# A change to a kernel

A Trainium2 kernel in Tile. Each change is traced through the code before it is run; then its result is given, and at the end why.

## The inputs

From the reference program:

~~~python
D_MODEL = 2048
BATCH = 1
SEQ = 1024
DEPTH = 1
DEC_BATCH = 1
DEC_SEQ = 256
PAST_LEN = 128
GRID_W = 64
NA_HEADS = 8
NA_HEAD_DIM = 128
NA_WIDTH = NA_HEADS * NA_HEAD_DIM
NA_WIN_ROWS = 8
NA_WIN_COLS = 16
ML_HEADS = 4
ML_HEAD_DIM = 256
ML_WIDTH = ML_HEADS * ML_HEAD_DIM
ML_CHUNK = 64
ML_CONV_W = 5
MIX_WIDTH = NA_WIDTH + ML_WIDTH
N_GATE_COLS = 2 * 2 * ML_HEADS
PROJ_COLS = 4 * NA_WIDTH + 5 * ML_WIDTH + N_GATE_COLS
RMS_EPS = 1e-6
kernel_name = 'hymba_na2d_mlstm_bidir_encoder'
_drawn_inputs = setup_inputs
def setup_inputs(seed: int = 0) -> dict:
    key = jax.random.key(seed)
    ks = jax.random.split(key, 12)
    nrm = jax.random.normal
    x_prompt = nrm(ks[0], (BATCH, SEQ, D_MODEL), jnp.float32)
    x_sample = nrm(ks[1], (DEC_BATCH, DEC_SEQ, D_MODEL), jnp.float32)
    ln_w = 1.0 + 0.02 * nrm(ks[2], (DEPTH, D_MODEL), jnp.float32)
    w_in = nrm(ks[3], (DEPTH, D_MODEL, PROJ_COLS), jnp.float32) * (D_MODEL ** -0.5)
    na_rpb = 0.1 * nrm(ks[4], (DEPTH, NA_HEADS, 2 * NA_WIN_ROWS - 1, 2 * NA_WIN_COLS - 1), jnp.float32)
    ml_conv_w = nrm(ks[5], (DEPTH, ML_CONV_W, 2 * ML_WIDTH), jnp.float32) * (ML_CONV_W ** -0.5)
    ml_conv_b = 0.02 * nrm(ks[6], (DEPTH, 2 * ML_WIDTH), jnp.float32)
    ig_b = 0.1 * nrm(ks[7], (DEPTH, 2, 1, ML_HEADS), jnp.float32)
    fg_b = jnp.linspace(3.0, 6.0, ML_HEADS, dtype=jnp.float32)[None, None, None, :] + 0.1 * nrm(ks[8], (DEPTH, 2, 1, ML_HEADS), jnp.float32)
    ml_gate_b = jnp.concatenate([ig_b, fg_b], axis=2)
    ml_norm_w = 1.0 + 0.02 * nrm(ks[9], (DEPTH, ML_WIDTH), jnp.float32)
    w_out = nrm(ks[10], (DEPTH, MIX_WIDTH, D_MODEL), jnp.float32) * (MIX_WIDTH ** -0.5)
    final_norm_w = 1.0 + 0.02 * nrm(ks[11], (D_MODEL,), jnp.float32)
    return {'x_prompt': x_prompt, 'x_sample': x_sample, 'ln_w': ln_w, 'w_in': w_in, 'na_rpb': na_rpb,
            'ml_conv_w': ml_conv_w, 'ml_conv_b': ml_conv_b, 'ml_gate_b': ml_gate_b, 'ml_norm_w': ml_norm_w,
            'w_out': w_out, 'final_norm_w': final_norm_w}
def setup_inputs(seed=0):
    import zlib
    import numpy as np
    out = dict(_drawn_inputs(seed))
    spreads = {}
    factors = {'ln_w': 6.038, 'na_rpb': 7.48, 'ml_conv_b': 8.0, 'ml_norm_w': 8.0, 'final_norm_w': 2.903}
    for name, (base, spread) in spreads.items():
        noise = np.random.default_rng([zlib.crc32(name.encode()), seed]).standard_normal(out[name].shape)
        drawn = base * np.exp(spread * noise) if base else spread * noise
        out[name] = __import__('jax').numpy.asarray(drawn.astype(out[name].dtype))
    for name, factor in factors.items():
        out[name] = (out[name] * factor).astype(out[name].dtype)
    return out
~~~

## The kernel

This version passes the check below. Parts that the changes do not touch are left out, as marked.

~~~python
from contextlib import ExitStack
from itertools import chain
import concourse.bass as bass
import concourse.tile as tile
from concourse import mybir
from concourse.masks import make_identity
from concourse._compat import with_exitstack
F32 = mybir.dt.float32
F32R = mybir.dt.float32r
AF = mybir.ActivationFunctionType
ALU = mybir.AluOpType
P = 128
D = 2048
# ... lines 14 to 16 left out
TT = TS + TP
GA, GB = 768, 512
GSZ, GOF = (GA, GB), (0, GA)
NA_H, ML_H = 8, 4
EPS = 1e-6
NEG = -1.0e30
# ... lines 23 to 35 left out
QT0, KT0, GT0, QK0, OT0, ZT0 = 0, 8, 16, 24, 40, 48
SECOND = (
    GT0 + 0, QK0 + 8, GT0 + 2, QK0 + 0, KT0 + 0, QK0 + 2, GT0 + 4, QK0 + 10, KT0 + 2, QK0 + 4, GT0 + 6, QK0 + 12, KT0 + 4, OT0 + 0, QK0 + 6, ZT0 + 0, QK0 + 14, KT0 + 6, QT0 + 4, QT0 + 6,
)
LATE = (2, 4, 6)
SUMS = (6, 5, 7, 3)
@with_exitstack
def kernel_body(
    ctx: ExitStack,
    tc: tile.TileContext,
    xT: bass.AP,
    xtok: bass.AP,
    w_in: bass.AP,
    w_g: bass.AP,
    w_vg: bass.AP,
    w_o: bass.AP,
    lnw: bass.AP,
    rpb_tab: bass.AP,
    conv_w: bass.AP,
    conv_b: bass.AP,
    gate_b: bass.AP,
    mlnw: bass.AP,
    fnw: bass.AP,
    y: bass.AP,
):
    nc = tc.nc
# ... lines 62 to 82 stand in the diff
    vS = {u: dram.tile([TT, 512], F32, tag=f"vS{u}", name=f"vS{u}") for u in range(NU)}
# ... lines 84 to 99 left out
    def tri(t, cm, base, fill_true):
# ... lines 101 to 123 left out
        raw = wa.tile([P, 1024], F32, tag="ra", name=f"xq{g}_{i}", bufs=NRA)
# ... lines 125 to 133 left out
        for _ in x_stats_steps(g, dgs):
            pass
    def x_stats_steps(g, dgs):
# ... lines 137 to 143 stand in the diff
                with tc.issue_after(last_split["ins"]) if g == 0 else ExitStack():
# ... lines 145 to 240 left out
    r_ctx, a_ctx = ExitStack(), ExitStack()
    xr = r_ctx.enter_context(tc.tile_pool(name="xr", bufs=1, side="right"))
    xa = a_ctx.enter_context(tc.tile_pool(name="xa", bufs=1))
    wa = a_ctx.enter_context(tc.tile_pool(name="wa", bufs=2))
# ... lines 245 to 257 left out
    def mm_c(o, w, x, first, last):
        for m, (a_, b_) in enumerate(((0, 0), (0, 1), (1, 0))):
            PE.matmul(o, w(a_), x(b_), start=first and m == 0, stop=last and m == 2)
    def pc(name):
        return wa.tile([P, GA], F32, tag="pc", name=name, bufs=NPC)
# ... lines 263 to 269 stand in the diff
            if (g_, kk) not in xg:
# ... lines 271 to 274 left out
        def load(kk, h):
            if kk == 7:
                r = pc(f"xr{kk}_{h}")
            elif h == 0:
# ... lines 279 to 301 left out
        idle = pc("idle")[:, :HALF].bitcast(F32R)
# ... lines 303 to 306 left out
            wr = wa.tile([P, 1024], F32, tag="ra", name=f"fr{kk}", bufs=NRA)
# ... lines 308 to 326 left out
            t12 = wa.tile([P, 2, HALF], F32R, tag="pc", name=f"fx{kk}", bufs=NPC)
# ... lines 328 to 398 left out
    def finish_a(n1, Cn):
        nm = f"A{n1}"
        for j in range(2):
            if n1 >= NCH:
                break
            if QK0 <= n1 < OT0:
                ct = n1 - QK0 + j
                DM.dma_start(qb[ct], Cn[j][:, GA - 4 :])
                cv = pc(f"{nm}cv{j}")
                yield from conv_taps(cv, Cn[j], ct, GA - 2, 2)
                hi = wa.tile([P, GA], F32R, tag="pc", name=f"{nm}ch{j}", bufs=NPC)
                store_conv(ct, cv, hi, Cn[j], ((0, GA - 2, 0),))
            else:
                if n1 < GT0:
                    store_qk(
                        n1 + j, Cn[j],
                        lambda dt: wa.tile([P, GA], dt, tag="pc", name=f"{nm}s{j}_{dt}", bufs=NPC),
# ... lines 416 to 421 left out
                elif n1 >= GT0:
                    th = pc(f"{nm}th{j}")
# ... lines 424 to 431 left out
        if n1 >= NCH:
            yield
# ... lines 434 to 440 stand in the diff
                    vo = wa.tile([P, GA], F32R, tag="pc", name=f"{nm}vo{tt}", bufs=NPC)
                    vo = vo[:, :512].rearrange("p (a d) -> p a d", a=2)
                else:
                    vo = wa.tile([P, 2, 256], F32R, tag="vo", name=f"{nm}vo{tt}", bufs=1)
# ... lines 445 to 451 stand in the diff
            a, b = raw[:, 0:272], raw[:, 272:544]
            ab = raw[:, 544:816]
            G.tensor_tensor(ab, a, b, op=ALU.add)
            for i, z, src, scale in ((1, 0, a, None), (2, 0, b, None), (3, 1, ab, None), (7, 1, a, -1.0)):
                t = wa.tile([P, GA], F32R, tag="pc", name=f"vgs{kk}{i}", bufs=NPC)
                t = t[:, :544].rearrange("p (h c) -> p h c", h=2)
                last_split["ins"] = split(t[:, 0], t[:, 1], src, scale).ins
                for tt in range(3):
                    for m, (xi, wi) in enumerate(((0, 0), (0, 1), (1, 0))):
                        PE.matmul(
                            banks[z, tt], xop(i, kk, xi)[:, tt * P : (tt + 1) * P], t[:, wi],
# ... lines 463 to 465 left out
                if i in (2, 7):
                    next(bg, None)
        for _ in bg:
            pass
        with tc.high_priority():
# ... lines 471 to 477 stand in the diff
                    vo = wa.tile([P, 2, 256], F32R, tag="vo", name=f"vgo{k}", bufs=1)
                store_v(0, k * P, vo, banks[z, tt][:, :256], rc)
                V.scalar_tensor_tensor(
# ... lines 481 to 487 stand in the diff
        Cn, C = [], []
        def results(j):
            Cn.append(pc(f"{nm}c{j}"))
# ... lines 491 to 495 left out
        def fold(i):
            if i == 1:
                evicted = S.copy(C[0], bk[1])
                if first:
                    with tc.issue_after(evicted.ins), tc.issue_after(last_split["ins"]):
                        next(bg, None)
            elif i == 6:
                plus(1, 0, 6)
            elif i == 7:
# ... lines 505 to 510 left out
            elif i == 2:
                plus(0, 0, 2)
                scaled(0)
            elif i == 3:
                plus(1, 1, 3)
                scaled(1)
        for r in range(4):
            if r == 2 and hook is not None:
                hook()
# ... lines 520 to 523 left out
            raw = wa.tile([P, 1024], F32, tag="ra", name=f"{nm}r{r}", bufs=NRA)
# ... lines 525 to 527 left out
                t = wa.tile([P, 256], F32, tag="wt", name=f"{nm}t{r}{i}", bufs=NWT)
# ... lines 529 to 531 left out
            for i in order:
# ... lines 533 to 554 left out
                elif i in (5, 4, 2) or first and r == 2:
                    with tc.issue_after(last_split["ins"]) if pinned else ExitStack():
                        next(bg, None)
        if first:
            return chain(bg, finish_a(n1, Cn))
        for _ in bg:
# ... lines 561 to 563 left out
    next(opening)
# ... lines 565 to 573 left out
    order = [OT0 + 2, OT0 + 4]
    rest = [KT0, OT0, *range(KT0 + 2, QK0, 2), *range(OT0 + 2, NCH, 2)]
    rest[rest.index(OT0 + 2)], rest[rest.index(OT0 + 4)] = QT0 + 4, QT0 + 6
    for i in range(NU):
        order += [QK0 + 2 * i, NCH + 2 * i, *rest[2 * i : 2 * i + 2]]
    order[3:6] = [KT0, OT0, NCH]
    pools = []
    def second_pools():
        r_ctx.close()
        for name, bufs in (("wb", 2), ("xp0", 1)):
            pools.append(ctx.enter_context(tc.tile_pool(name=name, bufs=bufs, side="right")))
    bg = opening
    for i, n1 in enumerate(order):
# ... lines 587 to 595 stand in the diff
        if k == 8:
            x_rstd(1)
    for _ in bg:
        pass
    a_ctx.close()
    wb, xp0 = pools
    late = ctx.enter_context(tc.tile_pool(name="late", bufs=1))
    mask_f, mask_b = (
        tri(late.tile([P, P], F32, tag=n, name=n), cm, 0, (0.0, NEG))
        for n, cm in (("mask_f", -1), ("mask_b", 1))
    )
    xp1 = ctx.enter_context(tc.tile_pool(name="xp1", bufs=1))
    def po(name):
        return wb.tile([P, 520], F32, tag="po", name=name, bufs=NPO)
# ... lines 610 to 624 left out
    def conv_b(o, ct):
        cv = po(f"pcv{ct}")
        yield from conv_taps(cv, o, ct, 516, 0)
        hi = wb.tile([P, 520], F32R, tag="po", name=f"pch{ct}", bufs=NPO)
# ... lines 629 to 635 stand in the diff
            for f_ in range(2):
                for q in range(2):
                    xs = X.get(8 * f_ + 2 * r + q)
                    c = (2 * f_ + q) * P
                    first, last = r + f_ + q == 0, r == 3 and f_ == 1 and q == 1
                    for j, passes in enumerate((FORTH, FORTH[::-1])):
                        for m, (wi, xi) in enumerate(passes):
                            PE.matmul(
                                pb[j], t[j][:, wi, c : c + P], xs[xi],
                                start=first and m == 0, stop=last and m == 2,
                            )
        out = []
        for j in range(2):
            o = po(f"pco{n1}_{j}")
            if QK0 <= n1 < OT0:
# ... lines 651 to 654 left out
                out_scaled(
                    o[:, 4:].rearrange("p (s c) -> p s c", s=2)[:, :, :256],
                    pb[j].rearrange("p (s c) -> p s c", s=2),
# ... lines 658 to 663 left out
            out_scaled(o, pb[j], rbs[1], n1)
            if n1 < GT0:
                store_qk(
                    n1 + j, o,
                    lambda dt: wb.tile([P, 520], dt, tag="po", name=f"ps{n1}_{j}_{dt}", bufs=NPO),
                    PARTS_B,
                )
            elif not late:
                DM.dma_start(pT[n1 + j][:, GA:], o)
            out.append(o)
        return out
    def late_gate(ch, X):
        held = []
# ... lines 677 to 679 left out
        for j, z_ in enumerate(proj_pair(ZT0 + ch, X, True)):
            k = 8 + ch + j
            th = po(f"lt{k}")[:, :GB]
# ... lines 683 to 685 left out
            held.append(z_)
# ... lines 687 to 692 left out
    def proj_v(u, X):
        gates = u == NA_H // 2
# ... lines 695 to 703 stand in the diff
            rawv = raw.rearrange("p (j f q c) -> p f q j c", j=2, f=2, q=2)
            graw = None
            for f_ in range(2):
                t = wb.tile([P, 1088], F32R, tag="wsp", name=f"wsv_{u}_{r}_{f_}", bufs=4)
                t = t[:, : 4 * w].rearrange("p (h c) -> p h c", h=2)
                if gates and graw is None:
                    graw = po(f"wg{r}")[:, :64].rearrange("p (f q c) -> p f q c", f=2, q=2)
# ... lines 711 to 720 left out
                for tt in range(nt):
                    for q in range(2):
                        first, last = r + f_ + q == 0, r == 3 and f_ == 1 and q == 1
                        xh, xl = X.get(8 * f_ + 2 * r + q)
                        for m, (xs, wi) in enumerate(((xh, 0), (xh, 1), (xl, 0))):
                            PE.matmul(
                                outs[tt],
                                xs[:, tt * P : (tt + 1) * P],
                                t[:, wi, q * w : (q + 1) * w],
                                start=first and m == 0 and (gates or tt % 2 == 0),
# ... lines 731 to 733 left out
        for tt in range(nt):
            o = wb.tile([P, 520], F32R, tag="po", name=f"vo{u}_{tt}", bufs=NPO)
            o = o[:, :512].rearrange("p (a d) -> p a d", a=2)
            store_v(u, GA + tt * P, o, outs[tt][:, :256], rc[:, tt : tt + 1])
            if gates:
                V.scalar_tensor_tensor(
                    gt[:, GA // P + tt, :], outs[tt][:, 256:272], rc[:, tt : tt + 1], gb_sb,
# ... lines 741 to 748 left out
    def na_tile(tag, shape, name, bufs, dt=F32):
        return ap.tile(shape, dt, tag=tag, name=name, bufs=bufs)
    def na_bias(nm, nkeys, h, boff):
        bt = na_tile("nbt", [P, NAK], f"{nm}bt", 2)[:, :nkeys]
# ... lines 753 to 759 stand in the diff
        sm = na_tile("sm", [P, 4], f"{nm}sm", 4)
        V.tensor_tensor_reduce(
            st, b[:, :nkeys], bt, -1.0, 3.0e38, ALU.add, ALU.min, sm[:, 0:1],
        )
        S.activation(st, st, AF.Exp, bias=sm[:, 0:1], scale=-1.0, accum_out=sm[:, 2:3])
        V.reciprocal(sm[:, 3:4], sm[:, 2:3])
# ... lines 766 to 772 stand in the diff
        bv = b[:, : n * P].rearrange("p (k q) -> p k q", q=P)
        S.copy(dst[0], bv)
        V.tensor_tensor(dst[1], bv, f(dst[0]), op=ALU.subtract)
    def na_sample(h):
        nm = f"nas{h}"
        qk = [na_tile("nq", [P, 2, TS], f"{nm}{n}", 2, F32R) for n in "qk"]
        for t, src in zip(qk, (qS[h], kS[h])):
            DM.dma_start(f(t), src[:, :, TP:])
        yield
        st = [
# ... lines 783 to 797 left out
        for t in range(2):
            na_transpose(
                f"{nm}_{t}", st[t], (0, 1),
                [
                    pt[:, z, :512].rearrange("p (s q) -> p s q", s=2)[:, :, t * P : (t + 1) * P]
                    for z in range(2)
# ... lines 804 to 810 stand in the diff
                    b[:, :TS], v[:, c, a_], pt[:, b_, c * TS : (c + 1) * TS],
# ... lines 812 to 818 left out
    def na_prompt(h):
        nm = f"nap{h}"
# ... lines 821 to 828 left out
        def block(c4):
            n2 = f"{nm}_{c4}"
            k = hd["k"]
            kc = KC0[c4]
            q = na_tile("nq", [P, 2, TS], f"{n2}q", 2, F32R)
# ... lines 834 to 838 left out
            if c4 == 0 or BKIND[c4] != BKIND[c4 - 1]:
                hd["bt"] = [
                    na_bias(f"{n2}_{rh}", NAK, h, (BKIND[c4] * 2 + rh) * NAK) for rh in range(2)
                ]
            st = [
                na_softmax(
                    f"{n2}_{rh}",
# ... lines 846 to 852 left out
            v = na_tile("nv", [P, 4, 2, P], f"{n2}v", NV, F32R)
# ... lines 854 to 858 left out
            pt = na_tile("npt", [P, 2, 768], f"{n2}pt", 2, F32R)
            for rh in range(2):
                na_transpose(
                    f"{n2}_{rh}", st[rh], ((1, 2, 0), (0, 1, 2))[rh],
                    [
                        pt[:, z].rearrange("p (s r q) -> p s r q", r=2, q=P)[:, :, rh, :]
                        for z in range(2)
# ... lines 866 to 872 stand in the diff
                for a_, b_ in ((0, 0), (0, 1), (1, 0)):
# ... lines 874 to 889 left out
            osum = na_tile("nst", [P, NAK], f"{n2}os", 4)[:, :256]
# ... lines 891 to 904 left out
    def ml_tris():
        t = xs2.tile([P, 512], F32, tag="gm", name="tris", bufs=2)
        return [
            tri(t[:, i * P : (i + 1) * P], cm, base, (1.0, 0.0))
            for i, (cm, base) in enumerate(((-1, 0), (1, 0), (1, -1), (-1, -1)))
        ]
    def ml_gates(sq, tris):
        nt, t0 = (2, 8) if sq == "s" else (8, 0)
        T = nt * P
        nm = f"mg{sq}"
        ig = gt[:, t0 : t0 + nt, 0:8]
        fg = gt[:, t0 : t0 + nt, 8:16]
        def sm(name):
            return late.tile([P, nt, 8], F32, tag=f"{nm}{name}", name=f"{nm}{name}")
        bd, bo, em = (sm(n) for n in ("bd", "bo", "em"))
        tmp = xs2.tile([P, 512], F32, tag="gm", name=f"{nm}tmp", bufs=2)
        lf, e, PL, EX, tot, mc, a1, mF = (
            tmp[:, i * nt * 8 : (i + 1) * nt * 8].rearrange("p (t c) -> p t c", c=8)
# ... lines 923 to 926 left out
        S.activation(e, e, AF.Exp, scale=-1.0)
# ... lines 928 to 934 stand in the diff
            PE.matmul(b[:, i * n8 : (i + 1) * n8], m, lf2, start=True, stop=True)
# ... lines 936 to 944 left out
        rfi, rma = (
            [xs2.tile([8, TP], F32, tag="gr", name=f"{nm}r{w_}{i}", bufs=4) for i in range(2)]
            for w_ in "im"
        )
# ... lines 949 to 961 stand in the diff
                V.tensor_tensor_scan(mr, rows[0], rows[1], 0.0, ALU.add, ALU.max)
# ... lines 963 to 966 left out
            for t in range(nt):
# ... lines 968 to 970 left out
            V.tensor_copy(
                mc[:, :, d * 4 : d * 4 + 4],
                b[:, d * 64 : d * 64 + n8].rearrange("p (t c) -> p t c", c=8)[:, :, d * 4 : d * 4 + 4],
            )
        S.activation(em, mc, AF.Exp, scale=-1.0)
# ... lines 976 to 982 stand in the diff
            V.tensor_copy(r[:, c * P : (c + cn) * P], b[0:8, : cn * P])
# ... lines 984 to 987 left out
        if nt == 2:
            return em, bd, bo, None, None, None
# ... lines 990 to 996 stand in the diff
            G.memset(sel, 1.0)
# ... lines 998 to 1008 left out
        nc_ = nt // 2
# ... lines 1010 to 1032 left out
    def ml_units(sq, h, gates):
        T, off = (TS, TP) if sq == "s" else (TP, 0)
        nc_ = T // 256
        nm = f"ml{sq}{h}"
# ... lines 1037 to 1065 left out
        def mm3(o, lhs, rhs, first, last):
            for m, (a_, b_) in enumerate(((0, 0), (0, 1), (1, 0))):
                PE.matmul(o, lhs(a_), rhs(b_), start=first and m == 0, stop=last and m == 2)
# ... lines 1069 to 1077 left out
        def state_unit(J):
            n1 = f"{nm}a{J}"
            cv = load_c(n1, 8 + 2 * h, J)
            vt = load_v(n1, J, hf(f"{n1}v"))
            yield
# ... lines 1083 to 1089 stand in the diff
                        tb[:, st * 256 + dt * P : st * 256 + (dt + 1) * P],
                        cv[:, dt, st * P : (st + 1) * P], ident,
                    )
            for d in range(2):
# ... lines 1094 to 1098 left out
                    kvf[J] = kvt(f"{n1}kf")
                for st in range(2):
# ... lines 1101 to 1107 stand in the diff
                            lambda b_: vt[:, b_, st, :], st == 0, st == 1,
# ... lines 1109 to 1111 left out
                    elif J == nc_ - 1:
# ... lines 1113 to 1122 left out
        def out_unit(J):
            n2 = f"{nm}_{J}"
            c0 = off + J * 256
            kk = load_s(f"{n2}k", ML_H + h, J)
            qt = load_s(f"{n2}q", h, J)
            al = mid(f"{n2}al", 512)
            DM.dma_start(al, aD[sq][h, J].rearrange("b c -> (b c)").partition_broadcast(P))
            al = al.rearrange("p (b c) -> p b c", b=2)
            dm = mid(f"{n2}dm", 512).rearrange("p (a c) -> p a c", a=2)
# ... lines 1132 to 1136 left out
            vt = load_v(n2, J, hf(f"{n2}v"))
# ... lines 1138 to 1144 stand in the diff
                        lambda b_: qt[:, b_, dt, :], dt == 0, dt == 1,
                    )
                for d in range(2):
                    hc = d * 4 + h
                    lo_, hi_ = (0, 256) if st == d else (st * P, (st + 1) * P)
                    n = hi_ - lo_
                    dd = sml(f"{n2}d{st}{d}", n)
                    ds = slice(st * P, (st + 1) * P)
                    S.activation(
                        dd[:, st * P - lo_ : st * P - lo_ + P], dm[:, d, ds], AF.Exp,
                        bias=bd[:, i, hc : hc + 1],
                    )
                    if st == d:
                        os_ = slice((1 - st) * P, (2 - st) * P)
# ... lines 1159 to 1161 left out
                    V.tensor_tensor(dd, dd, sb[:, lo_:hi_], op=ALU.mult)
                    ph = (mid if st == d else sml)(f"{n2}p{st}{d}", 2 * n, F32R)
                    ph = ph.rearrange("p (h c) -> p h c", h=2)
                    split(ph[:, 0], ph[:, 1], dd)
                    for e in range(lo_ // P, hi_ // P):
                        pp[d, e, st] = ph[:, :, e * P - lo_ : (e + 1) * P - lo_]
            if J > 0:
# ... lines 1169 to 1173 left out
                Cf = c_split(f"{n2}Cf", kvf[J - 1])
            if J in Cb:
                Cr = c_split(f"{n2}Cb", Cb[J])
            yield
            acc = {}
            for d in range(2):
                hc = d * 4 + h
                inter = J != (0, nc_ - 1)[d]
# ... lines 1182 to 1188 stand in the diff
                                lambda b_: C[:, b_, dt, :], dt == 0, dt == 1,
# ... lines 1190 to 1196 stand in the diff
                            b[:, :VW], lambda a_: pp[d, e, st][:, a_, :],
                            lambda b_: vt[:, b_, st, :], st == sts[0], st == sts[-1],
                        )
                    if inter:
                        V.tensor_tensor(x, x, b[:, :VW], op=ALU.add)
                        acc[d, e] = x
                    else:
                        acc[d, e] = b
            hs = mid(f"{n2}hs", 512).rearrange("p (h c) -> p h c", h=2)
            r = ap.tile([P, 8], F32, tag="smr", name=f"{n2}r", bufs=3)
            for e in range(2):
                for d in range(2):
                    hc = d * 4 + h
                    c = e * 2 + d
                    V.tensor_scalar(
                        r[:, c : c + 1], acc[d, e][:, 256:257], em[:, 2 * J + e, hc : hc + 1], None,
                        op0=ALU.max,
                    )
                    V.scalar_tensor_tensor(
                        r[:, c : c + 1], acc[d, e][:, 256:257], -1.0, r[:, c : c + 1],
# ... lines 1217 to 1219 left out
                S.mul(hs[:, e, :], acc[0, e][:, :256], r[:, e * 2 : e * 2 + 1])
                V.scalar_tensor_tensor(
                    hs[:, e, :], acc[1, e][:, :256], r[:, e * 2 + 1 : e * 2 + 2], hs[:, e, :],
                    op0=ALU.mult, op1=ALU.add,
                )
                jk = sml(f"{n2}jk{e}")
                S.activation(jk, hs[:, e, :], AF.Square, accum_out=r[:, 4 + e : 5 + e])
            rsqrt_mean(r[:, 6:8], r[:, 4:6], 2, 256.0)
            na = min(max(GA - c0, 0), 256) if 2 * h in LATE else 256
            zs = []
            for et in range(2):
                ch = 2 * h + et
                z_ = sml(f"{n2}zr{et}")
                zs.append(z_)
# ... lines 1234 to 1240 stand in the diff
                    PE.transpose(
                        tp[:, et * 256 + e * P : et * 256 + (e + 1) * P],
                        hs[:, e, et * P : (et + 1) * P], ident,
                    )
            for et in range(2):
                ch = 2 * h + et
                z_ = zs[et]
                if na:
                    V.scalar_tensor_tensor(
                        z_[:, :na], tp[:, et * 256 : et * 256 + na], w4_sb[:, ch : ch + 1], z_[:, :na],
                        op0=ALU.mult, op1=ALU.mult,
                    )
                if na < 256:
                    S.copy(z_[:, na:], tp[:, et * 256 + na : (et + 1) * 256])
# ... lines 1255 to 1261 left out
    class LazyX:
        def __init__(self):
            self.t = {}
        def get(self, k):
            if k not in self.t:
                self.t[k] = x_split(x_raw(wb, 520, "po", NPO, 1, k), k, 1)
            return self.t[k]
    def run(*streams):
        active = [[] for _ in streams]
        streams = [list(u) for u in streams]
        with tc.high_priority():
            while any(streams) or any(active):
                for todo, act in zip(streams, active):
                    if todo:
                        act.append(todo.pop(0))
                    for u_ in reversed(list(act)):
                        if next(u_, "end") == "end":
# ... lines 1279 to 1281 left out
    s_ctx, att_ctx = ExitStack(), ExitStack()
    xs2 = s_ctx.enter_context(tc.tile_pool(name="xs2", bufs=1))
# ... lines 1284 to 1300 left out
    XS3 = {6: (0, 0), 5: (0, 1), 4: (1, 0), 7: (1, 1)}
# ... lines 1302 to 1308 stand in the diff
        Cn = [xs2.tile([P, 520], F32, tag="sc", name=f"{nm}c0", bufs=2), po(f"{nm}c1")]
# ... lines 1310 to 1314 left out
        for s_, (i, bk, first) in enumerate(steps):
# ... lines 1316 to 1326 left out
            for q in range(2):
                t = wsp(f"{nm}s{i}{q}", 0, (wb, xs2)[q], (4, 3)[q])
                split(t[:, 0], t[:, 1], raw[:, q * 512 : (q + 1) * 512])
                for k in range(4):
# ... lines 1331 to 1337 left out
                    for m, (wi, xi) in enumerate(FORTH):
                        PE.matmul(
                            bk, t[:, wi, k * P : (k + 1) * P], xs[xi],
                            start=first and kk == 0 and m == 0, stop=kk == 7 and m == 2,
# ... lines 1342 to 1362 left out
        for _ in bg:
# ... lines 1364 to 1372 left out
    def finish_s(n1, Cn):
        for j, o in enumerate(Cn):
# ... lines 1375 to 1382 left out
            if n1 < GT0:
                store_qk(
                    n1 + j, o,
                    lambda dt: wb.tile([P, 520], dt, tag="po", name=f"S{n1}_{j}_{dt}", bufs=NPO),
# ... lines 1387 to 1392 left out
            elif n1 >= GT0:
                th = po(f"S{n1}th{j}")[:, :GB]
# ... lines 1395 to 1404 left out
    x_stats(1, lambda c: po(f"xdg1_{c}")[:, :256])
# ... lines 1406 to 1409 left out
    proj_pair(QT0, X)
# ... lines 1411 to 1421 stand in the diff
            if isinstance(u, tuple):
                if i:
                    proj_v(u[1], X)
            elif u not in SECOND and u != QT0:
                proj_pair(u, X)
    def paced(units, n):
        units = list(units)
        m = len(units)
        at = {(j * n) // m: u for j, u in enumerate(units)}
        return [at.get(j, iter(())) for j in range(n)]
    na = [[u for h in (2 * i, 2 * i + 1) for u in (na_sample(h), *na_prompt(h))] for i in range(ML_H)]
    run(
        [
            u for i in range(ML_H)
            for u in paced((u for sq in ("s", "p") for u in ml_units(sq, i, gates[sq])), len(na[i]))
        ],
        [u for us in na for u in us],
    )
# ... lines 1440 to 1446 stand in the diff
    XTAGS = [(xp0 if k in XFIRST else xp1, f"x{z}{k}") for k in range(KT) for z in "hl"]
# ... lines 1448 to 1450 left out
    def mix_block(kh, th, kk):
        t = mp.tile([P, TH], F32, tag=f"mb{kh}{th}{kk}", name=f"mb{kh}{th}{kk}")
# ... lines 1453 to 1465 left out
    ss = [mp.tile([P, 4], F32, tag=f"oss{t}", name=f"oss{t}") for t in range(2 * NT)]
    pair_of, last_load = {}, {}
    def w_block(kh, nb, kk, name):
        raw = po(f"wb_{name}")[:, :512]
# ... lines 1470 to 1489 left out
        nm = f"{p}_{i}_{kk}"
        n0, n1 = 2 * p, 2 * p + 1
# ... lines 1492 to 1520 left out
    def y_add(p, q, tt, bk, op=ALU.add):
# ... lines 1522 to 1524 left out
        for tt in range(NT):
# ... lines 1526 to 1538 left out
    def finish(th, tt, rs=None):
# ... lines 1540 to 1562 left out
    def finish_halves(tt, halves):
        rs, s1 = (mp.tile([P, 1], F32, tag="rs", name=f"rs{tt}{z}", bufs=4) for z in "ab")
        acc = mp.tile([P, 2], F32, tag="acc", name="acc")
# ... lines 1566 to 1586 left out
    def product(p, i, bk, first, each, loads=None, when=0):
        held = []
        now = []
        tail = (p, i) == (1, 2)
        def mms(tt, kk, m, w, last, cs=slice(0, 512), o=None):
# ... lines 1592 to 1597 left out
        for kk in range(8):
            nm = f"{p}_{i}_{kk}"
            if loads is not None and kk == when:
                with tc.issue_after(last_load["ins"]) if kk else ExitStack():
                    loads()
            with tc.issue_after(done[kk]) if done else ExitStack():
                ms, wsrc = operands(p, i, kk)
            if tail:
                m = [
                    mp.tile([P, TH], F32R, tag=f"mb{z}{z}{kk}", name=f"mo{nm}_{z}") for z in range(2)
                ]
            else:
                t = mp.tile([P, 2, TH], F32R, tag="mo", name=f"mo{nm}", bufs=4)
# ... lines 1611 to 1617 left out
            now.append(split(*w, wsrc).ins)
            if tail or kk >= 8 - HOLD:
                held.append((kk, m, w))
# ... lines 1621 to 1629 left out
        for tt in range(NT - tail):
            for kk, m, w in held:
                mms(tt, kk, m, w, kk == 7)
# ... lines 1633 to 1641 stand in the diff
            def each(tt):
# ... lines 1643 to 1738 left out
def kernel(**inputs):
# ... lines 1740 to 1748 left out
    for name, a in _layout(inputs).items():
        arrays[f"in_{name}_dram"] = a
        args.append(
            nc.dram_tensor(f"in_{name}_dram", a.shape, _mybir.dt.from_np(a.dtype), kind="ExternalInput").ap()
        )
    args.append(nc.dram_tensor("out_0_dram", (TT, D), F32, kind="ExternalOutput").ap())
# ... lines 1755 to 1759 left out
~~~

## The check

Each version is built for the chip and then run in the instruction-level simulator with its race detector on. The run must end, and the outputs must be finite and agree with the reference within bounds. A version can fail by a data race, a semaphore race, a deadlock, NaN or inf, wrong values, a read of memory that it has not written, or a refusal by the build. The simulator fills memory that was never written with NaN and refuses most reads of bytes that still belong to an earlier tile. Tile gives a tile its slot at its first write; tiles of one tag take their slots in the order in which the code first writes them, while other ready work may be reordered; a deadlock over slots is found when the kernel is built.

## Change 1, to the kernel above

~~~diff
--- before.py
+++ after.py
@@ -62,21 +62,12 @@
     V, S, G, PE, DM = nc.vector, nc.scalar, nc.gpsimd, nc.tensor, nc.sync
     const = ctx.enter_context(tc.tile_pool(name="const", bufs=1))
     dram = ctx.enter_context(tc.tile_pool(name="spill", bufs=1, space=bass.MemoryType.DRAM))
-    ps_ctx, psq = [ExitStack()], []
-    def psum_pool(**tags):
-        ps_ctx[-1].close()
-        ps_ctx.append(ExitStack())
-        ctx.enter_context(ps_ctx[-1])
-        psq.append((ps_ctx[-1].enter_context(
-            tc.tile_pool(name=f"ps{len(psq)}", bufs=3, space=bass.MemoryType.PSUM)), tags))
-    psum_pool(pr=3, a=5)
+    ps = ctx.enter_context(tc.tile_pool(name="ps", bufs=2, space=bass.MemoryType.PSUM))
+    BANKS = {"p": 2, "n": 2, "m": 4}
     def f(ap):
         return ap.bitcast(F32)
     def bank(tag, name):
-        ps, tags = psq[-1]
-        if tag not in tags:
-            tag = "n" if name[:2] == "na" else "m"
-        return ps.tile([P, 512], F32, tag=tag, name=name, bufs=tags[tag])
+        return ps.tile([P, 512], F32, tag=tag, name=name, bufs=BANKS[tag])
     pT = {n: dram.tile([P, TT], F32, tag=f"pT{n}", name=f"pT{n}") for n in range(GT0, NCH)}
     qS = [dram.tile([P, 2, TT], F32, tag=f"qS{h}", name=f"qS{h}") for h in range(NA_H)]
     kS = [dram.tile([P, 2, TT], F32, tag=f"kS{h}", name=f"kS{h}") for h in range(NA_H)]
@@ -137,7 +128,7 @@
         rc, rb = rcs[g], rbs[g]
         n = GSZ[g] // P // 2
         for c in range(2):
-            b = bank("a", f"rsps{g}_{c}")
+            b = bank("nm"[g], f"rsps{g}_{c}")
             dg = dgs(c)
             for t in range(n):
                 ts_ = slice(t * P, (t + 1) * P)
@@ -263,7 +254,7 @@
     def wsa(name):
         return wa.tile([P, 2, 256], F32R, tag="wsa", name=name, bufs=NWS)
     def first_tiles():
-        names = ("pr", "pr", "pr", "a", "a", "a", "a", "a")
+        names = "ppnnmmmm"
         pb = [bank(t, f"fb{j}")[:, :HALF] for j, t in enumerate(names)]
         raw = {}
         def ops(g_, kk):
@@ -434,7 +425,7 @@
             yield
             yield
             for tt in range(GA // P):
-                b = bank("a", f"{nm}v{tt}")
+                b = bank("n", f"{nm}v{tt}")
                 for j in range(2):
                     PE.transpose(b[:, j * P : (j + 1) * P], Cn[j][:, tt * P : (tt + 1) * P], ident)
                 if tt in (1, 3):
@@ -445,7 +436,7 @@
                 store_v((n1 - NCH) // 2, tt * P, vo, b[:, :256])
                 yield
     def unit_vg(bg):
-        banks = {(z, tt): bank("a" if z else "pr", f"vg{z}{tt}")[:, :272] for z in range(2) for tt in range(3)}
+        banks = {(z, tt): bank("mmm"[tt] if z else "ppn"[tt], f"vg{z}{tt}")[:, :272] for z in range(2) for tt in range(3)}
         for kk in range(8):
             raw = wa.tile([P, 1024], F32, tag="ra", name=f"vgr{kk}", bufs=NRA)
             DM.dma_start(raw[:, :544], w_vg[kk])
@@ -471,7 +462,7 @@
             for z, tt in banks:
                 k = 3 * z + tt
                 rc = rcs[0][:, k : k + 1]
-                if k % 2:
+                if k in (1, 2, 3, 4):
                     vo = wa.tile([P, GA], F32R, tag="pc", name=f"vgo{k}", bufs=NPC)
                     vo = vo[:, :512].rearrange("p (a d) -> p a d", a=2)
                 else:
@@ -481,7 +472,7 @@
                     gt[:, k, :], banks[z, tt][:, 256:], rc, gb_sb, op0=ALU.mult, op1=ALU.add
                 )
         return iter(())
-    def pair_a(n1, bg=iter(()), hook=None, first=False, pinned=False, tags=("pr",) * 3 + ("a",) * 4):
+    def pair_a(n1, bg=iter(()), hook=None, first=False, pinned=False, tags="ppnmmmm"):
         nm = f"A{n1}"
         order = (1, 5, 6, 4, 7, 2, 3)
         bk = {i: bank(t, f"{nm}b{i}")[:, :HALF] for i, t in zip(order, tags)}
@@ -587,9 +578,11 @@
         if n1 == NCH:
             bg = unit_vg(bg)
         elif i and order[i - 1] == NCH:
-            bg = pair_a(n1, bg, tags=("a", "a", "pr", "pr", "pr", "a", "a"))
+            bg = pair_a(n1, bg, tags="mnppnmm")
+        elif i == 1:
+            bg = pair_a(n1, bg, pinned=True, tags="ppnnmmm")
         else:
-            bg = pair_a(n1, bg, second_pools if i == len(order) - 1 else None, i == 0, i == 1)
+            bg = pair_a(n1, bg, second_pools if i == len(order) - 1 else None, i == 0)
         k = i - 4
         if 0 <= k < 8:
             x_square(1, k)
@@ -629,7 +622,7 @@
         store_conv(ct, cv, hi, o, ((0, 258, GA - 2), (260, 516, TP)))
     FORTH = ((0, 1), (0, 0), (1, 0))
     def proj_pair(n1, X, late=False):
-        pb = [bank("pr", f"pc{n1}_{j}") for j in range(2)]
+        pb = [bank("n" if n1 == QT0 else "p", f"pc{n1}_{j}") for j in range(2)]
         for r in range(4):
             raw = w_piece(w_in[n1 // 2, r], f"{n1}_{r}")
             t = [w_split(raw, j * 512, j * 512 + 512, f"{n1}_{r}{j}") for j in range(2)]
@@ -695,9 +688,9 @@
         w = 272 if gates else 256
         nt = GB // P
         if gates:
-            outs = [bank("a", f"pv{u}_{i}")[:, :w] for i in range(nt)]
+            outs = [bank("nnmm"[i], f"pv{u}_{i}")[:, :w] for i in range(nt)]
         else:
-            pb = [bank("pr", f"pv{u}_{i}") for i in range(nt // 2)]
+            pb = [bank("p", f"pv{u}_{i}") for i in range(nt // 2)]
             outs = [pb[t // 2][:, (t % 2) * 256 : (t % 2) * 256 + 256] for t in range(nt)]
         for r in range(4):
             raw = w_piece(w_in[NCH // 2 + u, r], f"v{u}_{r}")
@@ -753,7 +746,7 @@
         DM.dma_start(bt, rpb_tab[h, :, boff : boff + nkeys])
         return bt
     def na_softmax(nm, qs, ks, nkeys, bt):
-        b = bank("a", f"{nm}s")
+        b = bank("n", f"{nm}s")
         for i, (a_, b_) in enumerate(((0, 0), (0, 1), (1, 0))):
             PE.matmul(b[:, :nkeys], qs(a_), ks(b_), start=i == 0, stop=i == 2)
         st = na_tile("nst", [P, NAK], f"{nm}st", 4)[:, :nkeys]
@@ -766,7 +759,7 @@
         S.mul(st, st, sm[:, 3:4])
         return st
     def na_transpose(nm, st, order, dst):
-        b = bank("a", f"{nm}t")
+        b = bank("n", f"{nm}t")
         n = len(order)
         for i, c in enumerate(order):
             PE.transpose(b[:, i * P : (i + 1) * P], st[:, c * P : (c + 1) * P], ident)
@@ -804,7 +797,7 @@
                 ],
             )
         yield
-        b = bank("a", f"{nm}o")
+        b = bank("n", f"{nm}o")
         for c in range(2):
             for i, (a_, b_) in enumerate(((0, 0), (0, 1), (1, 0))):
                 PE.matmul(
@@ -866,7 +859,7 @@
                     ],
                 )
             yield
-            b = bank("a", f"{n2}o")
+            b = bank("n", f"{n2}o")
             b2 = b.rearrange("p (z c) -> p z c", z=2)
             ends = ((0, 0), (P, 3))
             for j, m in enumerate((1, 2)):
@@ -928,7 +921,7 @@
         S.activation(e, e, AF.Ln, bias=1.0)
         V.tensor_scalar(lf, fg, 0.0, None, op0=ALU.min)
         V.tensor_tensor(lf, lf, e, op=ALU.subtract)
-        b = bank("a", f"{nm}tri")
+        b = bank("m", f"{nm}tri")
         n8 = nt * 8
         lf2 = lf.rearrange("p t c -> p (t c)")
         for i, m in enumerate((*tris, ones)):
@@ -949,13 +942,13 @@
         for r_, (w_, src) in enumerate((("f", lf), ("i", ig))):
             r = rfi[r_]
             for c in range(0, nt, 4):
-                b = bank("a", f"{nm}{w_}{c}")
+                b = bank("m", f"{nm}{w_}{c}")
                 cn = min(4, nt - c)
                 for t in range(cn):
                     PE.transpose(b[0:8, t * P : (t + 1) * P], src[:, c + t, :], ident)
                 V.tensor_copy(r[:, c * P : (c + cn) * P], b[0:8, : cn * P])
             rows.append(r[:, :T])
-        b = bank("a", f"{nm}mc")
+        b = bank("m", f"{nm}mc")
         for d in range(2):
             mr = rma[d][:, :T]
             if d == 0:
@@ -976,7 +969,7 @@
         V.tensor_tensor(a1, PL, mc, op=ALU.subtract)
         r = rfi[0]
         for c in range(0, nt, 4):
-            b = bank("a", f"{nm}a{c}")
+            b = bank("m", f"{nm}a{c}")
             cn = min(4, nt - c)
             for t in range(cn):
                 PE.transpose(b[0:8, t * P : (t + 1) * P], a1[:, c + t, :], ident)
@@ -990,7 +983,7 @@
         F, B = slice(0, 4), slice(4, 8)
         ei, w = (sm(n) for n in ("ei", "w"))
         so = late.tile([P, nt // 2, 8], F32, tag=f"{nm}so", name=f"{nm}so")
-        b = bank("a", f"{nm}mp")
+        b = bank("m", f"{nm}mp")
         mc2 = mc.rearrange("p t c -> p (t c)")
         for i, (base, cm, dst) in enumerate(((1 - P, 1, mL), (0, -1, mF))):
             sel = po(f"{nm}sel{i}")[:, :P]
@@ -1083,7 +1076,7 @@
             if J == nc_ - 1:
                 hold["C"] = kvt(f"{nm}Cb")
             Cm = hold["C"]
-            tb = bank("a", f"{n1}tb")
+            tb = bank("m", f"{n1}tb")
             for st in range(2):
                 for dt in range(2):
                     PE.transpose(
@@ -1101,7 +1094,7 @@
                     src, sc = tb[:, st * 256 : (st + 1) * 256], w[:, 2 * J + st, hc : hc + 1]
                     split(kw[:, 0, st, :], kw[:, 1, st, :], src, sc)
                 for dt in range(2):
-                    b = bank("a", f"{n1}kv{d}{dt}")
+                    b = bank("m", f"{n1}kv{d}{dt}")
                     for st in range(2):
                         mm3(
                             b[:, :VW], lambda a_: kw[:, a_, st, dt * P : (dt + 1) * P],
@@ -1138,7 +1131,7 @@
             pp = {}
             for st in range(2):
                 i = 2 * J + st
-                sb = bank("a", f"{n2}s{st}")
+                sb = bank("m", f"{n2}s{st}")
                 for dt in range(2):
                     mm3(
                         sb[:, :256], lambda a_: kk[:, a_, dt, st * P : (st + 1) * P],
@@ -1182,7 +1175,7 @@
                 for e in range(2):
                     if inter:
                         C = Cf if d == 0 else Cr
-                        b = bank("a", f"{n2}in{d}{e}")
+                        b = bank("m", f"{n2}in{d}{e}")
                         for dt in range(2):
                             mm3(
                                 b[:, :VW], lambda a_: qt[:, a_, dt, e * P : (e + 1) * P],
@@ -1190,7 +1183,7 @@
                             )
                         x = sml(f"{n2}x{d}{e}", VW)
                         S.mul(x, b[:, :VW], ei[:, 2 * J + e, hc : hc + 1])
-                    b = bank("a", f"{n2}acc{d}{e}")
+                    b = bank("m", f"{n2}acc{d}{e}")
                     sts = [st for st in range(2) if (d, e, st) in pp]
                     for st in sts:
                         mm3(
@@ -1234,7 +1227,7 @@
                 if na:
                     DM.dma_start(z_[:, :na], pT[ZT0 + ch][:, c0 : c0 + na])
             yield
-            tp = bank("a", f"{n2}tp")
+            tp = bank("m", f"{n2}tp")
             for e in range(2):
                 V.tensor_scalar(hs[:, e, :], hs[:, e, :], r[:, 6 + e : 7 + e], None, op0=ALU.mult)
                 for et in range(2):
@@ -1302,7 +1295,7 @@
     BLOCK = {1: 0, 2: 1, 4: 3}
     def pair_s(n1, tag, bg):
         nm = f"S{n1}"
-        bx, by, bz = (bank(tag, f"{nm}b{i}") for i in "xyz")
+        bx, by, bz = (bank(t_, f"{nm}b{i}") for t_, i in zip(tag, "xyz"))
         x0, y0, z0, y1, z1 = bx[:, :256], by[:, :256], bz[:, :256], by[:, 256:], bz[:, 256:]
         conv = QK0 <= n1 < OT0
         off = (4, 262) if conv else (0, 256)
@@ -1411,11 +1404,10 @@
     operand_sums()
     bg = iter(())
     for i, n in enumerate(SECOND):
-        bg = pair_s(n, ("pr", "a")[i % 2], bg)
+        bg = pair_s(n, ("ppn", "mmm")[i % 2], bg)
     for _ in bg:
         pass
     s_ctx.close()
-    psum_pool(pr=2, n=2, m=4)
     ap = att_ctx.enter_context(tc.tile_pool(name="att", bufs=2))
     for i in range(ML_H):
         for u in (("v", 4 + i), QK0 + 8 + 2 * i, QK0 + 2 * i, ("v", i), QT0 + 2 * i, KT0 + 2 * i):
@@ -1440,7 +1432,6 @@
     for ch in LATE:
         last_gates = late_gate(ch, X)
     att_ctx.close()
-    psum_pool(pr=3, a=5)
     mp = ctx.enter_context(tc.tile_pool(name="mp", bufs=1))
     TH, NT = TT // 2, TT // P // 2
     yD = [dram.tile([P, 1024], F32, tag=f"yD{t}", name=f"yD{t}") for t in range(TT // P)]
@@ -1633,9 +1624,9 @@
             each(tt)
         if tail:
             finish_halves(NT - 1, halves)
-    slots = iter(("aaaaa" "ppp") * 8)
+    slots = iter("mmmmnnpp" * 10)
     def p_banks(p, j, n=NT):
-        return [bank("pr" if next(slots) == "p" else "a", f"po{p}_{j}_{i}") for i in range(n)]
+        return [bank(next(slots), f"po{p}_{j}_{i}") for i in range(n)]
     SUB = ALU.subtract
     for p in range(2):
         def reads(bk, *adds, done=None, fin=None):
~~~

### Trace

1. Hunks in the diff's order.
 - Pool: three successive PSUM pools (`pr=3, a=5`; `pr=2, n=2, m=4`; `pr=3, a=5`) become one pool `ps` with `BANKS = {"p": 2, "n": 2, "m": 4}`.
 - `x_stats_steps`: tag `"nm"[g]`.
 - `first_tiles`: `"ppnnmmmm"`.
 - `finish_a`: v tiles in `n`.
 - `pair_a`: default `"ppnmmmm"`; calls with `"mnppnmm"` after `unit_vg` and `"ppnnmmm"` for i = 1.
 - `proj_pair`: `n` for `QT0`, else `p`. `proj_v`: `"nnmm"` or `p`.
 - `na_*`: `n`. `ml_*`: `m`.
 - `pair_s`: `"ppn"` or `"mmm"`.
 - The two later `psum_pool` calls go.
 - `p_banks`: `"mmmmnnpp" * 10`.

2. Space and names. A tile `[P, 512]` in F32 is 2048 bytes per partition, one bank. 2 + 2 + 4 = 8 banks, and the Trainium skill gives PSUM 8 banks per partition, so the pool fills it exactly. `BANKS[tag]` raises a KeyError for "pr" or "a". Every printed `bank(` call passes p, n or m after the change: the strings index single letters, `"nnmm"[i]` with i to 3 (nt = 512/128 = 4), `"ppn"[tt]` and `"mmm"[tt]` with tt to 2. The `psum_pool` and `psq` names have no printed user left. Closed on the printed lines.

3. `first_tiles`. Eight tiles are live at once: fb0, fb1 in p, fb2, fb3 in n, fb4 to fb7 in m. That is 2, 2 and 4, exactly the slots. Closed.

4. Pair 0 (`OT0 + 2`), order 1, 5, 6, 4, 7, 2, 3 with `"ppnmmmm"`: b1, b5 in p, b6 in n, b4, b7, b2, b3 in m. They follow the fb tiles. Does the statistics tile rsps0_0 find a slot? It needs n; b6 holds one of two, so one remains, and rsps0_1 follows rsps0_0 in it. Formerly `a` had 5 slots, four held by the pair, also one left. The count is the same.

5. Pair 1 (`OT0 + 4`), `"ppnnmmm"`: b1, b5 in p, b6 and b4 in n, b7, b2, b3 in m. Here n is full. Would a statistics tile first written during this pair stall? It would come after b6 and b4 in n and wait for their folds. Pair 0 advances `opening` at i in (5, 4, 2), in addition on `first and r == 2`, and once in `fold(1)`, so roughly a dozen steps fall there, against 2 x 3 iterations of the statistics loop (n = 768/128/2 = 3). The yields in lines 145 onward and the rest of `opening` are left out, so completion in pair 0 is likely rather than shown. If rsps0_1 is already written, b6 and b4 only wait for its last reader and for that of pair 0's b6. `finish_a(OT0 + 2)`, the other work chained into pair 1, shows no `bank` call outside the `n1 >= NCH` branch. This stays the weakest point.

6. The order list. `order` starts OT0+2, OT0+4, QK0, KT0, OT0, NCH, QK0+2, NCH+2. So the branch `elif i == 1` meets neither the NCH branch nor the one after it (i = 6), and the last index is not 1, so the hook `second_pools` still reaches the last pair. `first` stays true at i = 0 and `pinned` at i = 1. Closed.

7. `unit_vg` at i = 5. Banks: vg00, vg01 in p, vg02 in n, vg10, vg11, vg12 in m; its background is `finish_a(OT0)`, which takes no printed bank. Pair i = 6 with `"mnppnmm"`: b1 takes the free m, b5 the free n, b6 and b4 wait for vg00 and vg01, b7 for vg02, b2 and b3 for the m tiles. The evacuation loop reads vg00 first and vg12 last and depends on none of pair 6's results. No cycle in PSUM.

8. `vo` tags in that loop. k = 0 and 5 use tag "vo" (one slot), k = 1, 2, 3, 4 use "pc". Can four consecutive pc tiles lock? Each is written from an already finished bank, stored by `store_v`, then released; none waits for a later pc tile. Even with fewer than four free slots they pass in turn. The view `vo[:, :512]` fits in GA = 768 columns. Both arms define `vo` for each k. Closed.

9. V units, e.g. NCH+2 at i = 7, finished during pair 8. `finish_a` yields three times, used by i = 5, 4, 2 of r = 0, so v0 is first written in r = 1, after b6 has its n slot. v0 to v5 pass through the other n slot, three in r = 1 and three in r = 2. Each is transposed, stored by `store_v` and released. No v tile waits for b6. Formerly this was the fifth `a` slot. Closed.

10. The second phase. `x_stats(1)` takes two m tiles in turn. `proj_v` with gates takes 2 n and 2 m, within the counts. `proj_pair(QT0)` takes two n tiles. The placement of `ml_gates` is partly in omitted lines; its printed banks (`tri`, the f and i groups, `mc`, `a`, `mp`) are consumed in sequence, with only one or two live, against 4 m slots. `pair_s` at i = 0 takes p, p, n; i = 1 takes m, m, m; i = 2 needs p, p, n again; the last, i = 19, takes m, m, m. Three tiles never exceed a tag: 2 + 1 or 3 of 4.

11. Could the changed banks upset accumulation? The Trainium skill's PSUM page says a first matmul clears the written bits of the entire bank on its quadrants. The pairs y0/y1 and z0/z1 still share one tile each, and `proj_v` keeps `gates or tt % 2 == 0` for its start: with gates each `outs[i]` is its own tile, without gates two halves share one tile as before. The change moves whole banks only, so no group joins a foreign bank.

12. Attention. The old rule there sent names beginning "na" to n, other "a" names to m, with p-type tiles in `pr=2`. The new explicit tags give the same mapping: na* in n (2), ml* in m (4), projections in p (2). QT0 is skipped by `u != QT0`, so its n case is not used there. Removing `psum_pool` removes a pool boundary, but a tile taking an old slot still waits for that slot's release through Tile, so no unordered reuse follows.

13. Output projection. `"mmmmnnpp"` has period 8, as had `"aaaaappp"`. Product 0 has tiles 0..4 = m m m m n; product 1 has 5..9 = n p p m m; product 2 has 10..14 = m m n n p. Tile 8 needs an m from tiles 0..3, and those are read per `each(tt)` at the end of product 0; tile 12 needs an n, from tile 4. With in-order release each tile k follows tile k - 8 exactly, as before. The iterator is now 80 long against 64, so it cannot run out earlier. Lines 1643 to 1738, which order the last reads, are left out; `product` shows `each(tt)` in ascending order.

14. Weighing. No certain fault was found: capacity is exact, every tag is known, live counts fit in each printed phase, and values do not depend on which bank is taken. The riskiest new access is b4 of pair 1 in n beside rsps0_1; the extra steps of `first and r == 2` very likely finish the statistics in pair 0. If that failed, the symptom would be a slot deadlock at build. The forecast is a pass, with that deadlock as the main alternative.

Verdict before the run: it passes the check (chance of passing: 83 in 100).

### Result

The version passed the check. It also gave the right result on a Trainium2 chip.

## Why change 1 passed

A near version deadlocked:

~~~text
DeadlockException: Deadlock detected!
Tile rsps0_1_1272 (needed by I-1296, InstMatmult from kernel.py::152) is waiting for a slot of tag 'b3' of pool 'ps' (bufs=1); all of that tag's slots are held by A42b4_1030.
Tile A24r0_1760 (needed by I-1761, InstDMACopy from kernel.py::527) is waiting for a slot of tag 'ra' of pool 'wa' (bufs=3); all of that tag's slots are held by A44r1_1518, A44r2_1593, A44r3_1668.
Tile A44b1_1416 (needed by I-1428, InstMatmult from kernel.py::262) is waiting for a slot of tag 'b0' of pool 'ps' (bufs=1); all of that tag's slots are held by A42b1_1027.
[cut]
~~~

From that version to this one (the hunks that bear on the fault; 24 others are left out):

~~~diff
--- before.py
+++ after.py
@@ -63,21 +63,10 @@
     const = ctx.enter_context(tc.tile_pool(name="const", bufs=1))
     dram = ctx.enter_context(tc.tile_pool(name="spill", bufs=1, space=bass.MemoryType.DRAM))
-    ps = ctx.enter_context(tc.tile_pool(name="ps", bufs=1, space=bass.MemoryType.PSUM))
-    rings = {}
-    def psum_rings(**tags):
-        rings.clear()
-        c = 0
-        for tag, n in tags.items():
-            rings[tag] = list(range(c, c + n))
-            c += n
-    psum_rings(pr=3, a=5)
+    ps = ctx.enter_context(tc.tile_pool(name="ps", bufs=2, space=bass.MemoryType.PSUM))
+    BANKS = {"p": 2, "n": 2, "m": 4}
     def f(ap):
         return ap.bitcast(F32)
     def bank(tag, name):
-        if tag not in rings:
-            tag = "n" if name[:2] == "na" else "m"
-        r = rings[tag]
-        r.append(r.pop(0))
-        return ps.tile([P, 512], F32, tag=f"b{r[-1]}", name=name)
+        return ps.tile([P, 512], F32, tag=tag, name=name, bufs=BANKS[tag])
     pT = {n: dram.tile([P, TT], F32, tag=f"pT{n}", name=f"pT{n}") for n in range(GT0, NCH)}
     qS = [dram.tile([P, 2, TT], F32, tag=f"qS{h}", name=f"qS{h}") for h in range(NA_H)]
@@ -140,5 +129,5 @@
         n = GSZ[g] // P // 2
         for c in range(2):
-            b = bank("a", f"rsps{g}_{c}")
+            b = bank("nm"[g], f"rsps{g}_{c}")
             dg = dgs(c)
             for t in range(n):
@@ -266,5 +255,5 @@
         return wa.tile([P, 2, 256], F32R, tag="wsa", name=name, bufs=NWS)
     def first_tiles():
-        names = ("pr", "pr", "pr", "a", "a", "a", "a", "a")
+        names = "ppnnmmmm"
         pb = [bank(t, f"fb{j}")[:, :HALF] for j, t in enumerate(names)]
         raw = {}
@@ -484,5 +473,5 @@
                 )
         return iter(())
-    def pair_a(n1, bg=iter(()), hook=None, first=False, pinned=False, tags=("pr",) * 3 + ("a",) * 4):
+    def pair_a(n1, bg=iter(()), hook=None, first=False, pinned=False, tags="ppnmmmm"):
         nm = f"A{n1}"
         order = (1, 5, 6, 4, 7, 2, 3)
@@ -590,7 +579,9 @@
             bg = unit_vg(bg)
         elif i and order[i - 1] == NCH:
-            bg = pair_a(n1, bg, tags=("a", "a", "pr", "pr", "pr", "a", "a"))
+            bg = pair_a(n1, bg, tags="mnppnmm")
+        elif i == 1:
+            bg = pair_a(n1, bg, pinned=True, tags="ppnnmmm")
         else:
-            bg = pair_a(n1, bg, second_pools if i == len(order) - 1 else None, i == 0, i == 1)
+            bg = pair_a(n1, bg, second_pools if i == len(order) - 1 else None, i == 0)
         k = i - 4
         if 0 <= k < 8:
~~~

The easiest place to break is the second statistics tile, `rsps0_1`, opened while the first pair's seven banks are live.

In the near version `bank` chose a fixed bank: `r.append(r.pop(0))` with `tag=f"b{r[-1]}"` and one slot per tag. `first_tiles` uses all eight banks once. Pair 42 (`OT0 + 2`) then puts its last four tiles in b3 to b6. `rsps0_0` gets b7 and `rsps0_1` gets b3. The message agrees: `rsps0_1` waits for 'b3' with "bufs=1", held by `A42b4`. Why `A42b4` is not released is not named; likely its fold needs the statistics or stands behind them. `A44b1` waiting for `A42b1` and `A24r0` waiting for 'ra' are likely consequences.

Here `bank("nm"[g], ...)` gives both statistics tiles tag `n`, whose two slots come from `bufs=BANKS[tag]`. With the default `"ppnmmmm"`, only `A42b6` takes an `n`. `rsps0_0` takes the other slot, and `rsps0_1` can follow it there once it is read, without waiting for any bank of pair 42. The rule, stated with the check, is that a slot is assigned at first write and shared within a tag.

The kernel before the change was protected likewise: `a` had five interchangeable slots, four used by the pair.

The trace in hindsight. The forecast was right. Step 4 decided it: `b6` holds one `n` slot and `rsps0_1` follows `rsps0_0` in the other. The near run shows that exact tile failing when its bank is fixed. Step 5 rested on left-out lines: its "roughly a dozen steps" depends on the branch ahead of the printed `elif`, and on the yields in `opening`. Steps 7, 9 and 10 also lean on unseen parts of `finish_a`, `finish_s` and `pair_s`, and step 13 on the unseen final reads. The result settles the open doubt over `n` in the second pair: no slot cycle arises. It does not show in which pair the statistics finish.

To carry over. When PSUM tiles move between tags or fixed banks, check for each background tile opened during a pair whether its slot can come free before that pair's folds. A ring of one-slot tags can bind it to a held bank although another bank will free sooner.
